# A change to a kernel

A Trainium2 kernel in Tile. Each change is traced through the code before it is run; then its result is given, and at the end why.

## The inputs

From the reference program:

~~~python
D_MODEL = 1024
BATCH = 1
SEQ = 256
DEPTH = 2
DEC_BATCH = 8
DEC_SEQ = 8
PAST_LEN = 2048
PAGE_SIZE = 128
N_EVEN = (DEPTH + 1) // 2
N_ODD = DEPTH // 2
EPS = 1e-6
SGU_CHUNK = 128
SGU_GROUPS = 4
SGU_WIDTH = D_MODEL
SGU_GROUP_DIM = SGU_WIDTH // SGU_GROUPS
RET_HEADS = 4
RET_DK = D_MODEL // 8
RET_DV = D_MODEL // 4
RET_CHUNK = 128
RET_ROPE_BASE = 10000.0
C_HEADS = 16
C_KV_HEADS = 4
C_HEAD_DIM = D_MODEL // C_HEADS
C_GROUP = C_HEADS // C_KV_HEADS
WINDOW = 128
C_ROPE_BASE = 150000.0
N_MEM = 256
MEM_HEADS = 4
MEM_HEAD_DIM = D_MODEL // MEM_HEADS
D_FF = 4 * D_MODEL
EVEN_SPLITS = (SGU_WIDTH, 2 * SGU_WIDTH, 2 * SGU_WIDTH + RET_HEADS * RET_DK,
               2 * SGU_WIDTH + 2 * RET_HEADS * RET_DK,
               2 * SGU_WIDTH + 2 * RET_HEADS * RET_DK + RET_HEADS * RET_DV)
EVEN_IN = 2 * SGU_WIDTH + 2 * RET_HEADS * RET_DK + 2 * RET_HEADS * RET_DV
EVEN_OUT = SGU_WIDTH + RET_HEADS * RET_DV
ODD_IN = (C_HEADS + 2 * C_KV_HEADS) * C_HEAD_DIM
~~~

The reference program's inputs, by name, type and shape:

~~~text
x_prompt: float32 [1, 256, 1024]
x_sample: float32 [8, 8, 1024]
state_ret: float32 [1, 8, 4, 128, 256]
cache_win_k: float32 [1, 8, 128, 4, 64]
cache_win_v: float32 [1, 8, 128, 4, 64]
cache_mem_k: float32 [2, 8, 256, 4, 256]
cache_mem_v: float32 [2, 8, 256, 4, 256]
mem_prompt: float32 [1, 256, 1024]
g_mix: float32 [2, 1024]
w_in_e: float32 [1, 1024, 5120]
sgu_ln_g: float32 [1, 1024]
sgu_ln_b: float32 [1, 1024]
w_spatial: float32 [1, 4, 128, 128]
b_spatial: float32 [1, 4, 128]
w_out_e: float32 [1, 2048, 1024]
w_qkv_o: float32 [1, 1024, 1536]
b_qkv_o: float32 [1, 1536]
sinks: float32 [1, 16]
w_out_o: float32 [1, 1024, 1024]
b_out_o: float32 [1, 1024]
g_cross: float32 [2, 1024]
g_mem: float32 [2, 1024]
w_mq: float32 [2, 1024, 1024]
w_mk: float32 [2, 1024, 1024]
w_mv: float32 [2, 1024, 1024]
w_mo: float32 [2, 1024, 1024]
g_ffn: float32 [2, 1024]
w_up: float32 [2, 1024, 4096]
w_down: float32 [2, 4096, 1024]
g_final: float32 [1024]
~~~

## The kernel

This version passes the check below. Parts that the changes do not touch are left out, as marked.

~~~python
from contextlib import ExitStack
import numpy as np
import concourse.bass as bass
import concourse.tile as tile
from concourse import mybir
from concourse._compat import with_exitstack
F32 = mybir.dt.float32
F32R = mybir.dt.float32r
I32 = mybir.dt.int32
AF = mybir.ActivationFunctionType
ALU = mybir.AluOpType
AXX = mybir.AxisListType.X
PSUM = bass.MemoryType.PSUM
P = 128
NT = 320
NPR = 256
KC = 8
EPS = 1e-6
NEG = -1.0e30
W2 = 5
JF, JS = 11, 5
CV = {}
_o = 0
for _n, _w in (("g_mix0", 8), ("g_cross0", 8), ("g_ffn0", 8), ("g_mix1", 8), ("g_cross1", 8), ("g_ffn1", 8),
               ("g_final", 8), ("g_mem0", 8), ("g_mem1", 8), ("b_qk", 10), ("b_out", 8), ("sink_s", 1),
               ("sink_p", 16), ("zeta", 4), ("zeta_s", 4), ("kmask", 4)):
    CV[_n] = (_o, _w)
    _o += _w
CVW = _o
CE = {}
_o = 0
for _n, _w in (("cos", 320), ("sin", 320), ("dec", 512), ("xi", 512), ("xi_s", 256),
               ("wt", 512), ("wd_s", 256), ("bs", 4 * 136)):
    CE[_n] = (_o, _w)
    _o += _w
CEW = _o
# ... lines 37 to 43 stand in the diff
class InOrder:
    on = False
    def __init__(self, tc, eng):
        self.tc, self.eng = tc, eng
    def __getattr__(self, name):
        f = getattr(self.eng, name)
        def call(*a, **k):
            r = f(*a, **k)
            return self.tc.keep_in_program_order(r) if InOrder.on else r
        return call
def in_order(f, *a):
    InOrder.on = True
    f(*a)
    InOrder.on = False
@with_exitstack
def decoder_step(ctx: ExitStack, tc: tile.TileContext, d, plan):
    nc = tc.nc
    V, A, G, T, S = nc.vector, nc.scalar, nc.gpsimd, nc.tensor, nc.sync
    V, A, G, T = [InOrder(tc, e) for e in (V, A, G, T)]
    pool = ctx.enter_context(tc.tile_pool(name="sb", bufs=1))
    pmm = ctx.enter_context(tc.tile_pool(name="pmm", bufs=1, space=PSUM))
    cnt = [0]
    def sb(shape, tag, bufs=1, dt=F32):
        cnt[0] += 1
        return pool.tile(list(shape), dt, tag=tag, bufs=bufs, name=f"{tag}_{cnt[0]}")
    def bank(kind="mm"):
        cnt[0] += 1
        return pmm.tile([P, 512], F32, tag=kind, bufs=4, name=f"{kind}_{cnt[0]}")
    X = sb([P, KC, NT], "X")
    cv = sb([P, CVW], "cv")
    ident = sb([P, P], "ident")
    ones = sb([P, P], "ones")
    ssq = sb([P, NT], "ssq")
    rsM = sb([P, 2], "rsM")
    RBM = sb([P, NPR], "RBM")
    def cvc(name, i=0, n=1):
        o = CV[name][0] + i
        return cv[:, o:o + n]
    V.memset(ones, 1.0)
    A.dma_start(cv, d["cv"])
    WEIGHTS = ("w_in", "w_out_e", "w_qkv", "w_out_o", "w_mq", "w_mk", "w_mv", "w_mo", "w_up", "w_down")
    EXTRA = {("vc", 0, 0, 0): "HH", ("vc", 0, 0, 1): "HL", ("vc", 0, 1, 0): "HH", ("vc", 0, 1, 1): "HL",
             ("vc", 1, 0, 0): "HH", ("vc", 1, 0, 1): "HL", ("vc", 1, 0, 2): "HH", ("vc", 1, 0, 3): "HL", ("mem",): "k8a"}
    at = [0]
    staged, halves = {}, {}
# ... lines 89 to 94 stand in the diff
                staged[i] = sb([P, 2048], ex)
            else:
                staged[i] = sb([P, KC, NT], ex, 2).rearrange("p c t -> p (c t)")[:, :2048]
            if i > 1:
                S.dma_start(staged[i], d["ws"][i])
        return staged[i]
    def split(i):
        if i >= len(plan) or i in halves or plan[i][0] not in WEIGHTS:
            return
        stage(i)
        halves[i] = []
        for hf in range(2):
            halves[i].append((sb([P, 1024], "whi", 4, F32R), sb([P, 1024], "wlo", 4, F32R)))
            if i > 1:
                split_part(i, hf * 1024, 1024)
    def split_part(i, o, w):
        src = staged[i][:, o:o + w]
        hi, lo = [t[:, o % 1024:o % 1024 + w] for t in halves[i][o // 1024]]
        A.activation(hi, src, AF.Copy)
        V.tensor_tensor(lo, src, hi.bitcast(F32), op=ALU.subtract)
    def nxt(key):
        i = at[0]
        assert plan[i] == key, (plan[i], key)
        at[0] += 1
        t = stage(i)
        staged.pop(i)
        return t
    def weights(key):
        i = at[0]
        assert plan[i] == key, (plan[i], key)
        at[0] += 1
        split(i)
        j = i + 1
        while j < min(i + 3, len(plan)) and plan[j][0] not in WEIGHTS:
            stage(j)
            j += 1
        split(j)
        staged.pop(i, None)
        return halves.pop(i)
    def ahead_of(*keys):
        for key in keys:
            i = plan.index(key)
            stage(i)
            split(i)
    late = []
    def hook(i, *fs, j=7):
        while len(late) <= i:
            late.append([])
        late[i].extend((j, f) for f in fs)
    def due(todo, j0, j1):
# ... lines 145 to 147 left out
    def gemm2(key, ah, al, n, evac, k0=0, nk=KC, serial=False):
# ... lines 149 to 154 left out
        for pr in range(npair):
            ps = [bank(), bank()]
            for j in range(2 * nk):
                k, oc = (j % nk, j // nk) if serial else (j // 2, j % 2)
                o = k * 256 * npair + (2 * pr + oc) * P
# ... lines 160 to 166 left out
                due(todo, 2 * nk * pr + j, 2 * nk * pr + j + 1)
# ... lines 168 to 170 left out
            else:
                evac(ps, pr)
    def gemm_tok(keys, ah, al, stk, nw, evac):
# ... lines 174 to 177 left out
        for key in keys:
            hl = weights(key)
            todo = late.pop(0) if late else []
            for kk in range(kper):
# ... lines 182 to 184 left out
                for tb in range(2):
                    c = slice(tb * P, (tb + 1) * P)
# ... lines 187 to 214 left out
    def rsqrt_into(y, t, shape):
        u = sb(shape, "nw_u", 2)
        V.tensor_scalar(u.bitcast(I32), t.bitcast(I32), 1, None, op0=ALU.logical_shift_right)
        V.tensor_scalar(y.bitcast(I32), u.bitcast(I32), -1.0, float(0x5F3759DF), op0=ALU.mult, op1=ALU.add)
        for _ in range(3):
            V.tensor_tensor(u, y, y, op=ALU.mult)
            V.scalar_tensor_tensor(u, u, -0.5, t, op0=ALU.mult, op1=ALU.mult)
            V.scalar_tensor_tensor(y, u, 1.5, y, op0=ALU.add, op1=ALU.mult)
    def rstd_tok(sq, nb, y, last=None):
# ... lines 224 to 229 left out
        V.tensor_scalar(t, ps[:, :nb], 1.0 / 1024.0, EPS, op0=ALU.mult, op1=ALU.add)
        rsqrt_into(y, t, [P, nb])
    def rstd_feat(nb, y, RB, ncol):
        dg = sb([P, 512], "w2", W2)
        pb = bank("at")
        for j in range(nb):
            w = min(P, ncol - j * P)
            V.tensor_scalar(dg[:, j * P:j * P + w], ident[:, P - w:], y[:, j:j + 1], None, op0=ALU.mult)
        T.matmul(pb[:, :ncol], ones, dg[:, :ncol], start=True, stop=True)
        A.activation(RB, pb[:, :ncol], AF.Copy)
    class Norm:
        def __init__(self, gname, tok=False):
            self.g, self.tok = gname, tok
        def square(self, c):
# ... lines 244 to 248 left out
            if c == KC - 1 and not self.tok:
                V.scalar_tensor_tensor(ssq, ssq, EPS * 1024.0 / P, t, op0=ALU.add, op1=ALU.add)
                return
            e = V if c == KC - 1 else G
            e.tensor_tensor(ssq, ssq, t, op=ALU.add)
        def chunk(self, c, sq=True):
            if c == 0:
                self.h = sb([P, KC, NT], "XH", 1, F32R)
                self.l = sb([P, KC, NT], "XL", 1, F32R)
            g = cvc(self.g, c)
            A.activation(self.h[:, c], X[:, c], AF.Copy, scale=g)
# ... lines 260 to 263 left out
        def finish(self):
            if not self.tok:
                def root():
# ... lines 267 to 271 left out
                    for o in (r, self.RB):
                        V.tensor_tensor(u, r, r, op=ALU.mult)
                        V.scalar_tensor_tensor(u, u, -0.5 / 1024.0, pb, op0=ALU.mult, op1=ALU.mult)
                        V.scalar_tensor_tensor(o, u, 1.5, r, op0=ALU.add, op1=ALU.mult)
# ... lines 276 to 289 left out
    def stacked(nm, t):
        V.tensor_copy(t[:, :, 0:64], nm.h[:, :, NPR:NT].bitcast(F32))
        V.tensor_copy(t[:, :, 64:128], nm.l[:, :, NPR:NT].bitcast(F32))
        return t
    def resid(psl, c0, norm, bias=None):
        for i, ps in enumerate(psl):
            c = c0 + i
            if bias is None:
                V.tensor_tensor(X[:, c], ps[:, :NT], X[:, c], op=ALU.add)
            else:
                V.scalar_tensor_tensor(X[:, c], ps[:, :NT], cvc(bias, c), X[:, c], op0=ALU.add, op1=ALU.add)
            if norm is not None:
                norm.chunk(c)
    def fold_sample(ps, w, top):
        a, b = (slice(64, 128), slice(0, 64)) if top else (slice(0, 64), slice(64, 128))
        lo = sb([P, 512], "w2", W2)
        A.activation(lo[a, :w], ps[b, :w], AF.Copy)
        o = sb([P, 512], "w2", W2)
        V.tensor_tensor(o[a, :w], ps[a, :w], lo[a, :w], op=ALU.add)
        return o[a, :w]
    def out(name, i, src):
        G.dma_start(d[name][i], src)
    zt = [None]
    def new_z():
        zt[0] = sb([P, 2080], "Z")
        G.memset(zt[0], 0.0)
# ... lines 316 to 321 left out
    class Mem:
# ... lines 323 to 329 left out
        def squares(self, c0):
            if c0 == 0:
                self.sm = sb([P, NT], "t2", 1)[:, :NPR]
            for c in range(c0, c0 + 4):
                if c == 0:
                    A.activation(self.sm, self.mt[:, c], AF.Square)
                else:
                    t = sb([P, NT], "sqt", 2)
                    A.activation(t[:, :NPR], self.mt[:, c], AF.Square)
                    V.tensor_tensor(self.sm, self.sm, t[:, :NPR], op=ALU.add)
        def round(self, c0, n):
# ... lines 341 to 344 left out
            for c in range(c0, c0 + n):
                g = cvc(f"g_mem{self.l}", c)
                A.activation(self.mh[:, c, :NPR], mt[:, c], AF.Copy, scale=g)
                V.scalar_tensor_tensor(self.ml[:, c, :NPR], mt[:, c], g, self.mh[:, c, :NPR].bitcast(F32),
                                       op0=ALU.mult, op1=ALU.subtract)
        def mk(self, g):
            if g == 0:
                self.mkT = sb([P, 2048], "k8a").rearrange("p (c t) -> p c t", c=KC)
            def evac(ps):
                for i in range(2):
                    V.tensor_tensor(self.mkT[:, 2 * g + i], ps[i][:, :NPR], RBM, op=ALU.mult)
            gemm2(("w_mk", self.l, g), self.mh, self.ml, NPR, evac)
            if g == 3:
                out("mem_k", self.l, self.mkT.rearrange("p c m -> p (c m)"))
        def mv(self, b):
            if b == 0:
                self.MV = sb([P, 2048], "k8b").rearrange("p (c t) -> p c t", c=2)
            def evac(ps):
                for mc in range(2):
                    A.activation(self.MV[:, mc, b * 512:(b + 1) * 512], ps[mc], AF.Copy, scale=rsM[:, mc:mc + 1])
# ... lines 365 to 367 left out
    class Cross:
        SC = 1.0 / 16.0
        def __init__(self, l, nm, mem, nxt_norm):
            self.l, self.nm, self.mem, self.nn = l, nm, mem, nxt_norm
            self.ss, self.pp, self.sm, self.rr = {}, {}, {}, {}
        def start(self):
            self.QP = sb([P, 3200], "k10")[:, :2048].rearrange("p (c t) -> p c t", c=KC)
            kk = sb([P, 1024], "k4")
# ... lines 376 to 379 left out
        def mq(self, g):
            def evac(ps):
                for i in range(2):
                    c = 2 * g + i
                    for bg in range(2):
                        o = NPR + bg * 32
# ... lines 386 to 388 left out
                    V.tensor_tensor(self.QP[:, c], ps[i][:, :NPR], self.nm.RB[:, :NPR], op=ALU.mult)
            gemm2(("w_mq", self.l, g), self.nm.h, self.nm.l, NT, evac)
        def kc(self, hp, b):
            if b == 0:
                self.ss[hp] = bank("at")
            kt = nxt(("kc", self.l, hp, b)).rearrange("p (h g c m) -> p h g c m", h=2, g=2, c=2)
            for dc in range(2):
                for h2 in range(2):
                    for bg in range(2):
                        r0 = h2 * 64 + bg * 32
                        T.matmul(self.ss[hp][r0:r0 + 32, :256],
                                 zcols(2 * (2 * hp + h2) + dc, bg, b), kt[:, h2, bg, dc],
# ... lines 401 to 409 left out
        def sample_softmax(self, hp):
            self.rr[hp] = sb([P, 1], "c_rr", 2)
            self.softmax(self.ss[hp][:, :256].unsqueeze(1), self.ps_s[:, hp:hp + 1], self.rr[hp], 1)
        def sample_tr(self, hp):
            tp = bank("at")
            for mc in range(2):
                T.transpose(tp[:, mc * P:(mc + 1) * P], self.ps_s[:, hp, mc * P:(mc + 1) * P], ident)
            for mc in range(2):
                for h2 in range(2):
                    for bg in range(2):
                        o = mc * P + h2 * 64 + bg * 32
                        V.tensor_copy(zdiag((2 * hp + h2) * 2 + mc, bg),
                                      tp[:, o:o + 32].rearrange("p (b t) -> p b t", b=4))
        def s1(self, n, hp):
            sp = bank("at")
            for h2 in range(2):
                h = 2 * hp + h2
                for dc in range(2):
                    T.matmul(sp[:, h2 * 256:(h2 + 1) * 256], self.QP[:, 2 * h + dc, n * P:(n + 1) * P],
# ... lines 429 to 431 left out
            self.softmax(sp.rearrange("p (h m) -> p h m", h=2), pp, sm, 2)
# ... lines 433 to 435 left out
        def s2(self, n, hp):
            pp = self.pp.pop((n, hp))
            tp = bank("at")
            for h2 in range(2):
                for mc in range(2):
                    T.transpose(tp[:, (h2 * 2 + mc) * P:(h2 * 2 + mc + 1) * P], pp[:, h2, mc * P:(mc + 1) * P], ident)
            A.activation(self.PT[:, 2 * hp:2 * hp + 2, :, n * P:(n + 1) * P],
                         tp.rearrange("p (h c q) -> p h c q", h=2, c=2), AF.Copy)
# ... lines 444 to 457 left out
        def pv(self, hp):
# ... lines 459 to 461 left out
            tp = bank("at")
            for dc in range(2):
                T.transpose(tp[:, dc * P:(dc + 1) * P], self.ot[:, hp, dc * P:(dc + 1) * P], ident)
            for h2 in range(2):
                h = 2 * hp + h2
                for dc in range(2):
                    c = 2 * h + dc
                    po = bank("at")
                    for mc in range(2):
                        T.matmul(po[:, :NPR], self.mem.MV[:, mc, c * P:(c + 1) * P], self.PT[:, h, mc],
                                 start=(mc == 0), stop=(mc == 1))
                    A.activation(self.OH[:, c, :NPR], po[:, :NPR], AF.Copy)
                    V.tensor_tensor(self.OL[:, c, :NPR], po[:, :NPR], self.OH[:, c, :NPR].bitcast(F32), op=ALU.subtract)
            c = slice(4 * hp, 4 * hp + 4)
            oh, ol = [t[:, c, NPR:NT].rearrange("p (h d) t -> p h d t", h=2) for t in (self.OH, self.OL)]
            tv = tp[:, :256].rearrange("p (d h t) -> p h d t", d=2, h=2)
            A.activation(oh, tv, AF.Copy)
            V.tensor_tensor(ol, tv, oh.bitcast(F32), op=ALU.subtract)
        def mo(self, kh, g):
            nn = self.nn if kh == 1 else None
            gemm2(("w_mo", self.l, kh, g), self.OH, self.OL, NT,
                  lambda ps, pr: resid(ps, 4 * g + 2 * pr, nn), k0=4 * kh, nk=4)
    def cross(l, nm, mem, nn, ahead):
        c = Cross(l, nm, mem, nn)
# ... lines 486 to 545 left out
        nn.finish()
    def mlp(l, nm, nn, hook=None):
        HQ = {}
        def up(q):
# ... lines 550 to 552 left out
            for g in range(4):
                def evac(ps, i0=0, g=g):
                    for i in range(len(ps)):
# ... lines 556 to 560 left out
                        A.activation(hh[:, c], s, AF.Copy)
                        V.tensor_tensor(hl[:, c], s, hh[:, c].bitcast(F32), op=ALU.subtract)
                gemm2(("w_up", l, q * 4 + g), nm.h, nm.l, NT, evac, serial=(g == 3))
        def down(q):
            hh, hl = HQ.pop(q)
            for g in range(4):
                gemm2(("w_down", l, q, g), hh, hl, NT,
                      lambda ps, i=0, g=g: resid(ps, 2 * g + i, nn if q == 3 else None),
# ... lines 569 to 586 left out
    def part(i, o, w):
        S.dma_start((st0, st1)[i][:, o:o + w], d["ws"][i][:, o:o + w])
    def rows(c, n):
        S.dma_start(X[:, c:c + n], d["x"][:, c * NT:(c + n) * NT])
# ... lines 591 to 601 left out
    S.dma_start(ident, d["ident"])
# ... lines 603 to 611 left out
    def squares():
        A.activation(ssq, X[:, 0], AF.Square)
        for c in range(1, KC):
            t = sb([P, NT], "t1", 3)
            A.activation(t, X[:, c], AF.Square)
            V.tensor_tensor(ssq, ssq, t, op=ALU.add)
        for i in range(2):
            V.tensor_copy(ssd[:, i * 64:i * 64 + 64], ssq[:, NPR:NT])
# ... lines 620 to 632 left out
    S.dma_start(ce[:, :640], d["ce"][:, :640])
# ... lines 634 to 636 left out
    def rs_second():
        nm.RB = sb([P, NT], "RB", 2)
        rstd_feat(3, nm.rs, nm.RB, NT)
        for n in ("cos", "sin"):
# ... lines 641 to 645 left out
    for qk in range(2):
        for g in range(2):
            def evac(ps, qk=qk, g=g):
                for i in range(2):
                    sw = sb([P, NT], "t0", 2)
                    A.activation(sw[0:64], ps[i][64:128, :NT], AF.Copy)
                    A.activation(sw[64:128], ps[i][0:64, :NT], AF.Copy)
                    a = sb([P, NT], "t1", 3)
                    V.tensor_tensor(a, ps[i][:, :NT], cec("cos"), op=ALU.mult)
                    V.tensor_tensor(sw, sw, cec("sin"), op=ALU.mult)
                    V.tensor_tensor(QK[:, qk * 4 + 2 * g + i], a, sw, op=ALU.add)
# ... lines 657 to 666 left out
            if qk == 1 and g == 0:
                S.dma_start(ce[:, 640:], d["ce"][:, 640:])
# ... lines 669 to 671 left out
    G.affine_select(out=wt, in_=wt, pattern=[[0, 4], [1, P]], compare_op=ALU.is_ge, fill=0.0,
                    base=0, channel_multiplier=-1)
    G.affine_select(out=wts, in_=wts, pattern=[[0, 4], [1, 64]], compare_op=ALU.is_ge, fill=0.0,
# ... lines 675 to 685 left out
    S.dma_start(decs, d["dec_s"])
    kz = [va[:, 2048:2560], vr[:, 2048:2560], kb8[64:128, 1280:1792]]
    qxi = cec("xi").rearrange("p (h t) -> p h t", h=4)
    def ret_scores():
        for n in range(2):
            sp = bank("at")
            for h in range(4):
                c = slice(n * P, (n + 1) * P)
                T.matmul(sp[:, h * P:(h + 1) * P], Kf[:, h, c], Qf[:, h, c], start=True, stop=True)
            V.tensor_tensor(scT[n], sp, cec("dec"), op=ALU.mult)
        sp = bank("at")
        for h in range(4):
            T.matmul(sp[64:128, h * 64:(h + 1) * 64], Kf[:, h, NPR:NT], Qf[:, h, NPR:NT], start=True, stop=True)
        V.tensor_tensor(scS, sp[64:128, :256], decs, op=ALU.mult)
        V.tensor_tensor(qxi, Qf[:, :, P:2 * P], qxi, op=ALU.mult)
        xis = cec("xi_s").rearrange("p (h t) -> p h t", h=4)
        for h in range(4):
            for bg in range(2):
                o = bg * 32
                V.tensor_tensor(zdiag(h, bg), Qf[:, h, NPR + o:NPR + o + 32].rearrange("p (b t) -> p b t", b=4),
                                xis[:, h, o:o + 32].rearrange("p (b t) -> p b t", b=4), op=ALU.mult)
    def ret_kz():
        for n in range(3):
            r = slice(0, P) if n < 2 else slice(64, P)
            o = n * P if n < 2 else NT - P
            tp = bank("at")
            for h in range(4):
                T.transpose(tp[:, h * P:(h + 1) * P], Kf[:, h, o:o + P], ident)
            for h in range(4):
                V.tensor_scalar(kz[n][:, h * P:(h + 1) * P], tp[r, h * P:(h + 1) * P],
# ... lines 716 to 718 left out
    for blk in range(2):
# ... lines 720 to 730 left out
        if blk == 0:
            S.dma_start(lngb.rearrange("p a c -> p (a c)"), d["lngb"])
# ... lines 733 to 736 left out
    def layer_norm():
# ... lines 738 to 740 left out
        V.tensor_scalar(lt, ag[:, :, 1], EPS, None, op0=ALU.add)
        rsqrt_into(lr, lt, [P, 3])
        for tb in range(3):
# ... lines 744 to 746 left out
            V.scalar_tensor_tensor(vt, vt, lr[:w, tb:tb + 1], lngb[:w, 1], op0=ALU.mult, op1=ALU.add)
        G.dma_start(d["sgu_v"], VA[2])
# ... lines 749 to 752 left out
    def ret_o(n, hp):
        po = bank("at")
        for h2 in range(2):
            h = 2 * hp + h2
            oc = po[:, h2 * 256:(h2 + 1) * 256]
# ... lines 758 to 761 left out
        ret_rms([po[:, 0:256], po[:, 256:512]], (n, hp))
    def ret_rms(parts, key):
# ... lines 764 to 769 left out
        V.tensor_scalar(tt[:, :k], ssx[:, :k], 1.0 / 256.0, EPS, op0=ALU.mult, op1=ALU.add)
# ... lines 771 to 775 left out
    def ret_tr(n, hp):
# ... lines 777 to 779 left out
        tp = bank("at")
        for i in range(2):
            for ec in range(2):
                o = (i * 2 + ec) * P
                T.transpose(tp[:, o:o + P], oo[:, i, ec * P:(ec + 1) * P], ident)
        if n < 2:
            A.activation(ON[0][:, hp * 4:hp * 4 + 4, n * P:(n + 1) * P], tp.rearrange("p (c t) -> p c t", c=4), AF.Copy)
        else:
            for i in range(2):
                A.activation(ON[0][:, i * 4:i * 4 + 4, NPR:NT].rearrange("p (h c) t -> p h c t", h=2),
                             tp[:, i * 256:(i + 1) * 256].rearrange("p (c h t) -> p h c t", c=2, h=2), AF.Copy)
    def ret_state(n, hp):
# ... lines 792 to 796 left out
        if n == 0:
            A.activation(ST[:, 2 * hp:2 * hp + 2], psn.rearrange("p (h e) -> p h e", h=2), AF.Copy)
        else:
            for h2 in range(2):
                h = 2 * hp + h2
                V.scalar_tensor_tensor(ST[:, h], ST[:, h], float(decay[h] ** 128), psn[:, h2 * 256:(h2 + 1) * 256],
                                       op0=ALU.mult, op1=ALU.add)
            if hp == 1:
                G.dma_start(d["ret_p"], ST.rearrange("p h e -> p (h e)"))
    pos = [None, None]
    stk = {}
    def ret_stack(j):
        if j == 0:
            stk["k"] = sb([P, 1024], "k4", 1, F32R).rearrange("p (g e) -> p g e", g=2)
            stk["v"] = sb([P, 2048], "k8a", 1, F32R).rearrange("p (g e) -> p g e", g=2)
            src, dst = kz[2], stk["k"]
        else:
            c = slice((j - 1) * 512, j * 512)
# ... lines 815 to 817 left out
        A.activation(hi, src, AF.Copy)
        V.tensor_tensor(lo, src, hi.bitcast(F32), op=ALU.subtract)
        for bg in range(2):
            r = slice(32 * bg, 32 * bg + 32)
            for q in range(4):
# ... lines 823 to 825 left out
                else:
                    A.activation(dst[32 * q:32 * q + 32, bg], x[r].bitcast(F32), AF.Copy)
# ... lines 828 to 847 left out
    def ret_upd(i, bg):
        st, km = kms[i], kms.pop((i, bg))
        for hp in range(2):
# ... lines 851 to 855 left out
            for h2 in range(2):
                h = 2 * hp + h2
                V.scalar_tensor_tensor(st[:, bg, h], st[:, bg, h], float(decay[h] ** 8),
                                       psn[:, h2 * 256:(h2 + 1) * 256], op0=ALU.mult, op1=ALU.add)
        G.dma_start(d["ret_s"][bg * 4 + i], st[:, bg].rearrange("p h e -> p (h e)"))
# ... lines 861 to 880 left out
    for blk in range(2):
        def evac(ps, blk=blk):
            cs = slice(blk * 512, (blk + 1) * 512)
            for tb in range(2):
                A.activation(VR[tb][:, cs], ps[tb], AF.Copy, scale=nm.rs[:, tb:tb + 1])
# ... lines 886 to 891 left out
    for g in range(4):
        def evac(ps, i0=0, g=g):
            for i in range(len(ps)):
# ... lines 895 to 901 left out
                T.matmul(mp[:, NPR:NT], kb8[:, c * P:(c + 1) * P], wts[:, g], start=True, stop=True)
                mix = sb([P, NT], "t2", 1)
                V.tensor_tensor(mix[:, :NPR].rearrange("p (n t) -> p n t", n=2),
                                mp[:, :NPR].rearrange("p (n t) -> p n t", n=2),
                                bsx[:, g:g + 1, 0:P].to_broadcast([P, 2, P]), op=ALU.add)
                V.tensor_tensor(mix[:, NPR:NT].rearrange("p (n t) -> p n t", n=8),
                                mp[:, NPR:NT].rearrange("p (n t) -> p n t", n=8),
                                bsx[:, g:g + 1, P:P + 8].to_broadcast([P, 8, 8]), op=ALU.add)
                V.tensor_tensor(z, z, mix, op=ALU.mult)
                A.activation(AHh[:, c], z, AF.Copy)
# ... lines 912 to 920 left out
    hook(5, lambda: rstd_feat(2, rsM, RBM, NPR), j=13)
    BH = sb([P, KC, NT], "HH", 2, F32R)
    BL = sb([P, KC, NT], "HL", 2, F32R)
    for g in range(4):
        def evac(ps, i0=0, g=g):
            for i in range(len(ps)):
# ... lines 927 to 931 left out
                A.activation(BH[:, c], z, AF.Copy)
# ... lines 933 to 947 left out
    co = cst1[:, :COW]
    A.dma_start(co, d["co"])
    def coc(name):
        o, w = CO[name]
        return co[:, o:o + w]
    XS = stacked(nm, sb([P, KC, P], "k4", 1, F32R))
    QA = sb([P, 3200], "k10").rearrange("p (c t) -> p c t", c=10)
    QAv = QA.rearrange("p (g f) t -> p g f t", f=2)
    cosw, sinw = coc("cos"), coc("sin")
    m1 = coc("m1")
    VW = cst1[:, COW:COW + 768].rearrange("p (b c) -> p b c", b=3)
    bv = coc("bv")
    def qk_group(g):
        def evac(ps):
# ... lines 962 to 968 left out
            V.scalar_tensor_tensor(p, za, ba, cosw, op0=ALU.add, op1=ALU.mult)
            V.scalar_tensor_tensor(q, zb, bb, sinw, op0=ALU.add, op1=ALU.mult)
# ... lines 971 to 973 left out
            V.scalar_tensor_tensor(p, za, ba, sinw, op0=ALU.add, op1=ALU.mult)
            V.scalar_tensor_tensor(q, zb, bb, cosw, op0=ALU.add, op1=ALU.mult)
            V.tensor_tensor(QA[:, 2 * g + 1], p, q, op=ALU.add)
# ... lines 977 to 980 left out
    def sink_softmax(s, nh, mx, nsk, sk, sums, per):
# ... lines 982 to 989 left out
        if per:
            V.tensor_tensor(es, nm_, sk, op=ALU.add)
# ... lines 992 to 994 left out
        V.tensor_tensor(sums, sums, es, op=ALU.add)
        V.reciprocal(sums, sums)
        for h in range(nh):
            V.tensor_scalar(s[:, h], s[:, h], sums[:, h:h + 1], None, op0=ALU.mult)
    us, up_, uo = {}, {}, {}
    def w1(n, gp, tag):
        gs = range(4) if n == 0 else (2 * gp, 2 * gp + 1)
        kw = 512 // len(gs)
        sp = [bank("at") for _ in range(4)]
        for j, g in enumerate(gs):
            for f in range(2):
                for kv in range(4):
                    r = slice(32 * kv, 32 * kv + 32)
                    T.matmul(sp[kv][:, j * kw:(j + 1) * kw], QAv[r, g, f, n * P:(n + 1) * P], QA[r, 8 + f, :kw],
                             start=(f == 0), stop=(f == 1))
        big = sb([P, 2080 if tag == "Z" else 2048], tag)
        msk = m1[:, P:256] if n == 0 else m1
        nh = len(gs)
        for kv in range(4):
            s = big[:, kv * 512:(kv + 1) * 512].rearrange("p (h k) -> p h k", k=kw)
            mx = sb([P, nh], "w_mx", 4)
            for j in range(nh):
                V.tensor_tensor_reduce(out=s[:, j], in0=sp[kv][:, j * kw:(j + 1) * kw], in1=msk, op0=ALU.add,
                                       op1=ALU.max, scale=1.0, scalar=NEG, accum_out=mx[:, j:j + 1])
            sums = sb([P, nh], "w_sm", 4)
            i0 = CV["sink_p"][0] - CV["sink_s"][0] + kv * 4 + gs[0]
            sink_softmax(s, nh, mx, nsink[:, i0:i0 + nh], cvc("sink_p", kv * 4 + gs[0], nh), sums, True)
            us[n, gp, kv] = s
    def w2f(n, gp, kv):
        s = us.pop((n, gp, kv))
        tp = bank("at")
        pt = sb([P, 512], "w2", W2)
        for j in range(4):
            if n == 0:
                T.transpose(tp[:, j * P:(j + 1) * P], s[:, j], ident)
            else:
                T.transpose(tp[:, j * P:(j + 1) * P], s[:, j % 2, (j // 2) * P:(j // 2 + 1) * P], ident)
        A.activation(pt, tp, AF.Copy)
        up_[n, gp, kv] = pt
    def w3(n, gp, pr):
        po = bank("at")
        ng = 4 if n == 0 else 2
        w = ng * P
        pts = [up_.pop((n, gp, 2 * pr + i)) for i in range(2)]
        for kb in range(n + 1):
            for i in range(2):
                k = 2 * pr + i
                T.matmul(po[i * 64:i * 64 + 64, :w], VW[:, kb, k * 64:(k + 1) * 64], pts[i][:, kb * w:(kb + 1) * w],
                         start=(kb == 0), stop=(kb == n))
        src = po[:, :w].rearrange("p (g q) -> p g q", g=ng)
        c0 = pr * 4 + 2 * gp
        oh = OH[:, c0:c0 + ng, n * P:(n + 1) * P]
        A.activation(oh, src, AF.Copy)
# ... lines 1048 to 1055 stand in the diff
                r = slice(32 * kv, 32 * kv + 32)
                G.tensor_copy(qb[r, f, :, kv].rearrange("p b (g t) -> p b g t", g=4),
# ... lines 1058 to 1110 stand in the diff
                         ptc[:, b, pr * 64:(pr + 1) * 64], start=False, stop=(b == 7))
            for k2 in range(2):
                ro = slice(k2 * 64, k2 * 64 + 64)
                src = po[ro].rearrange("p (b k g t) -> p k g b t", b=8, k=2, g=4)[:, k2]
                oh = OH[ro, pr * 4:pr * 4 + 4, NPR:NT].rearrange("p g (b t) -> p g b t", b=8)
                ol = OL[ro, pr * 4:pr * 4 + 4, NPR:NT].rearrange("p g (b t) -> p g b t", b=8)
                A.activation(oh, src, AF.Copy)
                V.tensor_tensor(ol, src, oh.bitcast(F32), op=ALU.subtract)
    qk_group(4)
    def evac(ps):
        for tb in range(2):
# ... lines 1122 to 1127 stand in the diff
        G.dma_start(d["wv_p"], VW[:, 1])
        G.dma_start(d["wv_n"], VW[64:128, 2])
    gemm_tok([("w_qkv", 5)], nm.h, nm.l, XS, 256, evac)
    hook(2, lambda: w1(1, 0, "k8b"), j=9)
    hook(3, lambda: w2f(1, 0, 0), lambda: w2f(1, 0, 1), j=9)
    hook(4, lambda: w3(1, 0, 0), lambda: w2f(1, 0, 2), lambda: w2f(1, 0, 3), rows_out, j=3)
    hook(4, lambda: w1(0, 0, "Z"), j=13)
    hook(5, lambda: w3(1, 0, 1), ws_prep, j=5)
    hook(6, lambda: w2f(0, 0, 0), lambda: w2f(0, 0, 1), j=3)
    hook(6, lambda: w3(0, 0, 0), lambda: w2f(0, 0, 2), lambda: w2f(0, 0, 3), j=13)
    hook(7, lambda: w3(0, 0, 1), j=3)
    hook(7, lambda: w1(1, 1, "k8b"), j=9)
    for g in range(4):
        qk_group(g)
    for g in range(4):
        mem1.mk(g)
    hook(0, lambda: ws_scores(0), j=5)
    hook(1, lambda: w2f(1, 1, 0), lambda: w2f(1, 1, 1), j=1)
    hook(1, lambda: w3(1, 1, 0), lambda: w2f(1, 1, 2), lambda: w2f(1, 1, 3), lambda: ws_scores(1), j=9)
    hook(2, lambda: w3(1, 1, 1), lambda: ws_tr(0))
    hook(3, lambda: ws_tr(1), j=3)
    hook(3, ws_pv, j=11)
    mem1.mv(0)
    mem1.mv(1)
    new_z()
    nc1 = Norm("g_cross1")
    hook(0, lambda: ahead_of(("vc", 1, 0, 0), ("vc", 1, 0, 1)))
    for g in range(4):
        gemm2(("w_out_o", g), OH, OL, NT, lambda ps, i=0, g=g: resid(ps, 2 * g + i, nc1, "b_out"),
              serial=(g == 3))
    nc1.finish()
    nf = Norm("g_ffn1")
    cross(1, nc1, mem1, nf, True)
    class Final:
        def chunk(self, c):
            if c == 0:
                self.Y = sb([P, 3200], "k10")[:, :2560].rearrange("p (c t) -> p c t", c=8)
                self.eps = sb([P, 1], "eps")
                V.memset(self.eps, EPS)
            if c < KC - 1:
                Norm.square(self, c)
                if c == 0:
                    A.activation(warm, ssq[:, 0:1], AF.Sqrt)
            else:
                self.last = sb([P, NT], "sqt", 2)
                A.activation(self.last, X[:, c], AF.Square)
            A.activation(self.Y[:, c], X[:, c], AF.Copy, scale=cvc("g_final", c))
    fin = Final()
    mlp(1, nf, fin)
    ps = bank("at")
    tp = [[bank(kind) for _ in range(3)] for kind in ("at", "mm")]
    def turn(c):
        for j in range(3):
            o = min(j * P, NT - P)
            T.transpose(tp[c // 4][j][:, (c % 4) * P:(c % 4 + 1) * P], fin.Y[:, c, o:o + P], ident)
# ... lines 1183 to 1194 left out
    V.tensor_scalar(tt, ps[:, :3], 1.0 / 1024.0, EPS, op0=ALU.mult, op1=ALU.add)
    V.reciprocal(rs, rs)
    V.tensor_tensor(u, rs, rs, op=ALU.mult)
    V.scalar_tensor_tensor(u, u, -0.5, tt, op0=ALU.mult, op1=ALU.mult)
    V.scalar_tensor_tensor(rs, u, 1.5, rs, op0=ALU.add, op1=ALU.mult)
    yo = sb([P, CSW], "cst")[:, :3072].rearrange("p (b c) -> p b c", b=3)
    for j in range(3):
        w = min(P, NT - j * P)
        r = slice(P - w, P)
        V.tensor_scalar(yo[r, j, :512], tp[0][j][r], rs[r, j:j + 1], None, op0=ALU.mult)
        A.activation(yo[r, j, 512:], tp[1][j][r], AF.Copy, scale=rs[r, j:j + 1])
        S.dma_start(d["y"][j * P:j * P + w, :512], yo[r, j, :512])
        S.dma_start(d["y"][j * P:j * P + w, 512:], yo[r, j, 512:])
def _plan():
# ... lines 1209 to 1235 left out
    p += mqk(0)
    for b in range(2):
        p += [("w_mk", 0, 2 * b), ("w_mk", 0, 2 * b + 1)] + [(("kc", 0, b, 2 - 2 * b + i)) for i in range(2)]
    p += [("w_mv", 0, 0, 0), ("w_mv", 0, 0, 1), ("kc", 0, 1, 2), ("kc", 0, 1, 3)]
    p += [("w_mv", 0, 1, 0), ("w_mv", 0, 1, 1)] + [("vc", 0, 0, b) for b in range(4)]
    p += mo(0) + mlp(0)
    p += [("w_qkv", 4), ("w_qkv", 5), ("w_qkv", 0), ("w_qkv", 1), ("w_qkv", 2), ("w_qkv", 3)]
    p += [("w_mk", 1, g) for g in range(4)] + [("w_mv", 1, 0, 0), ("wk",), ("w_mv", 1, 0, 1), ("w_mv", 1, 1, 0),
                                               ("w_mv", 1, 1, 1), ("wv",)]
    p += [("w_out_o", g) for g in range(4)] + mqk(1) + [("kc", 1, 0, 2), ("kc", 1, 0, 3)] + [("kc", 1, 1, b) for b in range(4)]
    p += [("vc", 1, 0, b) for b in range(4)] + mo(1) + mlp(1)
    return p
def _fm(x):
    n, dm = x.shape
    return np.ascontiguousarray(x.T.reshape(dm // P, P, n).transpose(1, 0, 2))
def _vec(g):
    return g.reshape(-1, P).T
def _rope(half, base, pos):
    inv = (np.float64(base) ** (-(np.arange(half, dtype=np.float32) / np.float32(half)).astype(np.float64))).astype(np.float32)
    ang = (pos.astype(np.float32)[:, None] * inv[None, :]).astype(np.float32).astype(np.float64)
    return np.cos(ang).T, np.sin(ang).T
def _consts():
    f = np.float32
    pos = np.concatenate([np.arange(256), np.tile(2048 + np.arange(8), 8)])
    c, s = _rope(64, 10000.0, pos)
    ce = {"cos": np.concatenate([c, c]), "sin": np.concatenate([-s, s])}
    c, s = _rope(32, 150000.0, pos)
    co = {"cos": np.tile(c, (4, 1)), "sin": np.tile(s, (4, 1))}
    gam = 1.0 - 2.0 ** (-5.0 - np.arange(4))
    ks = 128.0 ** -0.5
    i = np.arange(128)
    df = i[None, :] - i[:, None]
    dec = np.where(df >= 0, gam[:, None, None] ** np.maximum(df, 0)[None], 0.0) * ks
    ce["dec"] = dec.transpose(1, 0, 2).reshape(128, 512)
    t8 = np.arange(8)
    d8 = t8[None, :] - t8[:, None]
    dec8 = np.where(d8 >= 0, gam[:, None, None] ** np.maximum(d8, 0)[None], 0.0) * ks
    ds = np.zeros((128, 4, 64))
    for b in range(8):
        ds[b * 8:b * 8 + 8, :, b * 8:b * 8 + 8] = dec8.transpose(1, 0, 2)
    ce["dec_s"] = ds.reshape(128, 256)[:64]
    xi = gam[:, None] ** (i + 1.0)[None]
    ce["xi"] = np.tile(xi.reshape(1, 512), (128, 1))
    xs = np.tile(gam[:, None] ** (t8 + 1.0)[None], (1, 8))
    ce["xi_s"] = np.tile(xs.reshape(1, 256), (128, 1))
    zeta = (gam[None] ** (127.0 - i)[:, None]) * ks
    zs = np.zeros((128, 4))
    zs[64:] = np.tile(gam[None] ** (7.0 - t8)[:, None], (8, 1)) * ks
    km = np.zeros((128, 4))
    km[i, (i % 32) // 8] = 1.0
    k = np.arange(256)
# ... lines 1287 to 1299 stand in the diff
    d32 = np.arange(32)
    cols = []
    for g in range(4):
        for hf in range(2):
            cols += [(kv * 4 + g) * 64 + hf * 32 + d32 for kv in range(4)]
    for hf in range(2):
        cols += [1024 + kv * 64 + hf * 32 + d32 for kv in range(4)]
    cols.append(1280 + np.arange(256))
    return np.concatenate(cols)
def _out_rows():
    d64 = np.arange(64)
    return np.concatenate([((2 * pr + k2) * 4 + g) * 64 + d64 for pr in range(2) for g in range(4) for k2 in range(2)])
def _pack(plan, a):
    ws = np.empty((len(plan), P, 2048), np.float32)
    qkv = a["w_qkv_o"][0][:, _qkv_cols()]
    woo = a["w_out_o"][0][_out_rows()]
    def fm2(w, g):
        return w[:, g * 256:(g + 1) * 256].reshape(8, P, 256).transpose(1, 0, 2).reshape(P, 2048)
    def tok(w, c0, kh):
        return w[kh * 512:(kh + 1) * 512, c0:c0 + 512].reshape(4, P, 512).transpose(1, 0, 2).reshape(P, 2048)
    for i, key in enumerate(plan):
        n = key[0]
        if n == "w_in":
            w = a["w_in_e"][0]
            r = tok(w, key[2], key[3]) if key[1] == "tok" else fm2(w, key[2] // 256)
        elif n == "w_out_e":
            r = fm2(a["w_out_e"][0][key[1] * 1024:(key[1] + 1) * 1024], key[2])
        elif n == "w_qkv":
            r = fm2(qkv, key[1])
        elif n == "w_out_o":
            r = fm2(woo, key[1])
        elif n == "w_mv":
            r = tok(a["w_mv"][key[1]], key[2] * 512, key[3])
        elif n == "w_down":
            r = fm2(a["w_down"][key[1]][key[2] * 1024:(key[2] + 1) * 1024], key[3])
        elif n == "w_mo":
            r = tok(a["w_mo"][key[1]], key[3] * 512, key[2])
        elif n in ("w_mk", "w_mq", "w_up"):
            r = fm2(a[n][key[1]], key[2])
        elif n == "mem":
            r = _fm(a["mem_prompt"][0]).reshape(P, 2048)
        elif n == "kc":
            _, l, hp, b = key
            t = a["cache_mem_k"][l][b::4, :, 2 * hp:2 * hp + 2]
            r = t.reshape(2, 256, 2, 2, P).transpose(4, 2, 0, 3, 1).reshape(P, 2048)
        elif n == "vc":
            _, l, hp, b = key
            t = a["cache_mem_v"][l][b::4, :, 2 * hp:2 * hp + 2]
            r = t.reshape(2, 2, P, 2, 256).transpose(2, 3, 0, 1, 4).reshape(P, 2048)
        elif n == "state":
            r = a["state_ret"][0][key[1]::4].transpose(2, 0, 1, 3).reshape(P, 2048)
        elif n == "wk":
            r = a["cache_win_k"][0].reshape(8, P, 4, 2, 32).transpose(2, 4, 3, 0, 1).reshape(P, 2048)
        elif n == "wv":
            r = a["cache_win_v"][0].transpose(1, 0, 2, 3).reshape(P, 2048)
        ws[i] = r
    return ws
def kernel(**inputs):
# ... lines 1358 to 1361 left out
    ce, co, zeta, zs, km = _consts()
    wsp = a["w_spatial"][0]
    ce["wt"] = wsp.transpose(2, 0, 1).reshape(P, 512)
# ... lines 1365 to 1367 left out
    ce["wd_s"] = w8.reshape(P, 256)
    bsp = a["b_spatial"][0]
    ce["bs"] = np.tile(np.concatenate([bsp, bsp[:, :8]], 1).reshape(1, -1), (P, 1))
    cols = _qkv_cols()
    bq = a["b_qkv_o"][0]
    co["bv"] = np.tile(bq[1280:][None], (P, 1))
# ... lines 1374 to 1380 left out
    x = np.concatenate([a["x_prompt"][0], a["x_sample"].reshape(64, 1024)])
    arrays = {
        "x": _fm(x).reshape(P, KC * NT),
        "cv": np.concatenate([cv[n] for n in CV], 1),
        "ce": np.concatenate([ce[n] for n in CE], 1),
        "co": np.concatenate([co[n] for n in CO], 1),
        "ident": np.eye(P, dtype=f),
        "dec_s": ce.pop("dec_s"),
        "lngb": np.tile(np.concatenate([a["sgu_ln_g"][0], a["sgu_ln_b"][0]])[None], (P, 1)),
# ... lines 1390 to 1394 left out
    plan = _plan()
    nc = bacc.Bacc("TRN2", target_bir_lowering=False, num_devices=1)
    d = {n: nc.dram_tensor(n, v.shape, F32, kind="ExternalInput").ap() for n, v in arrays.items()}
    d["ws"] = nc.dram_tensor("ws", (len(plan), P, 2048), F32, kind="ExternalInput").ap()
    for n, s in outs.items():
        d[n] = nc.dram_tensor("o_" + n, s, F32, kind="ExternalOutput").ap()
    with tile.TileContext(nc) as tc:
        decoder_step(tc, d, plan)
    arrays["ws"] = _pack(plan, a)
    res = run_bass_kernel_spmd(nc, [arrays], core_ids=[0]).results[0]
    o = {n: np.asarray(res["o_" + n]).reshape(s) for n, s in outs.items()}
    y = o["y"]
    mk = o["mem_k"].reshape(2, P, KC, 256).transpose(0, 3, 2, 1).reshape(2, 1, 256, 4, 256)
    mv = o["mem_v"].reshape(2, P, 2, 1024).transpose(0, 2, 1, 3).reshape(2, 1, 256, 4, 256)
    rp = o["ret_p"].reshape(P, 4, 256).transpose(1, 0, 2)[None, None]
    rs = o["ret_s"].reshape(8, P, 4, 256).transpose(0, 2, 1, 3)[None]
    sv = o["sgu_v"].reshape(1, 8, 8, 4, 256)
    def unrot(t):
        n = t.shape[2]
        return t.reshape(4, 32, 2, n).transpose(3, 0, 2, 1).reshape(n, 4, 64)
    wkp = unrot(o["wk_p"])[None, None]
    wvp = o["wv_p"].reshape(1, 1, P, 4, 64)
    wks = np.empty((1, 8, P, 4, 64), f)
    wks[0, :, :120] = o["wk_s"].reshape(4, 32, 2, 8, 120).transpose(3, 4, 0, 2, 1).reshape(8, 120, 4, 64)
    wks[0, :, 120:] = unrot(o["wk_n"]).reshape(8, 8, 4, 64)
    wvs = np.empty((1, 8, P, 4, 64), f)
    wvs[0, :, :120] = o["wv_s"].transpose(1, 0, 2).reshape(8, 120, 4, 64)
    wvs[0, :, 120:] = o["wv_n"].reshape(8, 8, 4, 64)
    c = np.ascontiguousarray
    return (c(y[:256])[None], c(y[256:]).reshape(8, 8, 1024), c(mk), c(mv), c(rp), c(rs), c(sv), c(wkp), c(wvp), wks, wvs)
~~~

## The check

Each version is built for the chip and then run in the instruction-level simulator with its race detector on. The run must end, and the outputs must be finite and agree with the reference within bounds. A version can fail by a data race, a semaphore race, a deadlock, NaN or inf, wrong values, a read of memory that it has not written, or a refusal by the build. The simulator fills memory that was never written with NaN and refuses most reads of bytes that still belong to an earlier tile. Tile gives a tile its slot at its first write; tiles of one tag take their slots in the order in which the code first writes them, while other ready work may be reordered; a deadlock over slots is found when the kernel is built.

## Change 1, to the kernel above

~~~diff
--- before.py
+++ after.py
@@ -37,7 +37,7 @@
 CSW = max(CEW, 3072)
 CO = {}
 _o = 0
-for _n, _w in (("cos", 320), ("sin", 320), ("m1", 256), ("ms_c", 128), ("ms_n", 512), ("bv", 256)):
+for _n, _w in (("cos", 320), ("sin", 320), ("m1", 256), ("ms_c", 136), ("dm", 64), ("bv", 256)):
     CO[_n] = (_o, _w)
     _o += _w
 COW = _o
@@ -89,6 +89,11 @@
     def stage(i):
         if i not in staged:
             ex = EXTRA.get(plan[i])
+            if plan[i] == ("wk",):
+                staged[i] = sb([P, 2176], "Z")
+                S.dma_start(staged[i].rearrange("p (a s) -> p a s", a=16)[:, :, :P],
+                            d["ws"][i].rearrange("p (a s) -> p a s", a=16))
+                return staged[i]
             if ex is None:
                 staged[i] = sb([P, 2048], "stage", 3)
             elif ex == "k8a":
@@ -1048,8 +1053,8 @@
         V.tensor_tensor(OL[:, c0:c0 + ng, n * P:(n + 1) * P], src, oh.bitcast(F32), op=ALU.subtract)
     sm_ = {}
     def ws_prep():
-        qb = sb([P, KC, NT], "XH").rearrange("p a c -> p (a c)")[:, :2048]
-        qb = qb.rearrange("p (f b k x) -> p f b k x", f=2, b=8, k=4)
+        qx = sb([P, KC, NT], "XH").rearrange("p a c -> p (a c)")
+        qb = qx[:, :2048].rearrange("p (f b k x) -> p f b k x", f=2, b=8, k=4)
         G.memset(qb, 0.0)
         for f in range(2):
             for kv in range(4):
@@ -1058,53 +1063,59 @@
                               QAv[r, 0:4, f, NPR:NT].rearrange("p g (b t) -> p b g t", b=8))
         xl = sb([P, KC, NT], "XL").rearrange("p a c -> p (a c)")
         sm_["qb"] = qb
-        sm_["sw"] = xl[:, :1536].rearrange("p (b k) -> p b k", b=8)
-        sm_["ptc"] = xl[:, 1536:2560].rearrange("p (b k) -> p b k", b=8)
-        sm_["ptn"] = sb([P, 1024], "k4")[64:128].rearrange("p (b k) -> p b k", b=8)
+        ptn = sb([P, 1024], "k4").rearrange("p (b k) -> p b k", b=8)
+        G.memset(ptn, 0.0)
+        sm_["sw"] = xl[:, :1088].rearrange("p (b k) -> p b k", b=8)
+        sm_["ptc"] = xl[:, 1088:2112].rearrange("p (b k) -> p b k", b=8)
+        sm_["ptn"] = ptn
+        sm_["new"] = qx[:, 2048:].rearrange("p (b k) -> p b k", b=8)
     def ws_scores(half):
         qb, sw = sm_["qb"], sm_["sw"]
         if half == 0:
             sm_["kt"] = nxt(("wk",)).rearrange("p (f b s) -> p f b s", f=2, b=8)
             G.dma_start(d["wk_s"], sm_["kt"][:, :, :, 8:P])
         kt = sm_["kt"]
-        msn = coc("ms_n").rearrange("p (b k) -> p b k", b=8)
-        msc = coc("ms_c")
+        if half == 0:
+            A.activation(kt[:, :, :, P:], QAv[:, 4, :, NPR:NT].rearrange("p f (b t) -> p f b t", b=8), AF.Copy)
         for bp in range(2 * half, 2 * half + 2):
             sp = bank("at")
             for b2 in range(2):
                 b = 2 * bp + b2
                 for f in range(2):
                     lq = qb[:, f, b].rearrange("p k x -> p (k x)")
-                    T.matmul(sp[:, b2 * 192:b2 * 192 + P], lq, kt[:, f, b], start=(f == 0), stop=(f == 1))
-                for f in range(2):
-                    lq = qb[:, f, b].rearrange("p k x -> p (k x)")
-                    T.matmul(sp[:, b2 * 192 + P:b2 * 192 + 192], lq, QAv[:, 4, f, NPR:NT], start=(f == 0), stop=(f == 1))
-            spv = sp[:, :384].rearrange("p (b k) -> p b k", b=2)
-            V.tensor_tensor(sw[:, 2 * bp:2 * bp + 2, 0:P], spv[:, :, 0:P],
-                            msc.unsqueeze(1).to_broadcast([P, 2, P]), op=ALU.add)
-            V.tensor_tensor(sw[:, 2 * bp:2 * bp + 2, P:192], spv[:, :, P:192], msn[:, 2 * bp:2 * bp + 2], op=ALU.add)
+                    T.matmul(sp[:, b2 * 136:(b2 + 1) * 136], lq, kt[:, f, b], start=(f == 0), stop=(f == 1))
+            V.tensor_tensor(sw[:, 2 * bp:2 * bp + 2], sp[:, :272].rearrange("p (b k) -> p b k", b=2),
+                            coc("ms_c").unsqueeze(1).to_broadcast([P, 2, 136]), op=ALU.add)
         mx = sb([P, 4], "w_mx", 4)
         sums = sb([P, 4], "w_sm", 4)
         s = sw[:, 4 * half:4 * half + 4]
         V.tensor_reduce(mx, s, axis=AXX, op=ALU.max)
         sink_softmax(s, 4, mx, nsink[:, 0:1], cvc("sink_s"), sums, False)
+        hb = slice(4 * half, 4 * half + 4)
+        V.tensor_tensor(sm_["new"][:, hb].rearrange("p b (c t) -> p b c t", c=8),
+                        s[:, :, P:].unsqueeze(2).to_broadcast([P, 4, 8, 8]),
+                        coc("dm").rearrange("p (b c) -> p b c", b=8)[:, hb].unsqueeze(3).to_broadcast([P, 4, 8, 8]),
+                        op=ALU.mult)
     def ws_tr(q4):
         sw, ptc, ptn = sm_["sw"], sm_["ptc"], sm_["ptn"]
         tp = bank("at")
         tn = bank("at")
         for j in range(4):
-            b = q4 * 4 + j
-            T.transpose(tp[:, j * P:(j + 1) * P], sw[:, b, 0:P], ident)
-            T.transpose(tn[:, j * P:(j + 1) * P], sw[:, b, 64:192], ident)
+            T.transpose(tp[:, j * P:(j + 1) * P], sw[:, q4 * 4 + j, 0:P], ident)
+        for j in range(2):
+            b = q4 * 4 + 2 * j
+            T.transpose(tn[:, j * P:(j + 1) * P], sm_["new"][:, b:b + 2].rearrange("p b k -> p (b k)"), ident)
         A.activation(ptc[:, q4 * 4:q4 * 4 + 4], tp.rearrange("p (b x) -> p b x", b=4), AF.Copy)
-        V.tensor_copy(ptn[:, q4 * 4:q4 * 4 + 4], tn[64:128].rearrange("p (b x) -> p b x", b=4))
+        for par in range(2):
+            r = slice(64 * par, 64 * par + 64)
+            V.tensor_copy(ptn[r, q4 * 4 + par:q4 * 4 + par + 3:2], tn[r, :256].rearrange("p (b x) -> p b x", b=2))
     def ws_pv():
         ptc, ptn = sm_["ptc"], sm_["ptn"]
         vt = nxt(("wv",)).rearrange("p (b c) -> p b c", b=8)
         G.dma_start(d["wv_s"], vt[8:P])
         for pr in range(2):
             po = bank("at")
-            T.matmul(po.rearrange("p (b x) -> p b x", b=8), VW[64:128, 2, pr * P:(pr + 1) * P],
+            T.matmul(po.rearrange("p (b x) -> p b x", b=8), VW[:, 2, pr * P:(pr + 1) * P],
                      ptn[:, :, pr * 64:(pr + 1) * 64], start=True, stop=False)
             for b in range(8):
                 T.matmul(po[:, b * 64:(b + 1) * 64], vt[:, b, pr * P:(pr + 1) * P],
@@ -1122,6 +1133,7 @@
             V.scalar_tensor_tensor(VW[:, tb], ps[tb][:, :256], nm.rs[:, tb:tb + 1], bv, op0=ALU.mult, op1=ALU.add)
         fs = fold_sample(ps[2], 256, True)
         V.scalar_tensor_tensor(VW[64:128, 2], fs, nm.rs[64:128, 2:3], bv[64:128], op0=ALU.mult, op1=ALU.add)
+        A.activation(VW[0:64, 2], VW[64:128, 2], AF.Copy)
     def rows_out():
         G.dma_start(d["wk_p"], QA[:, 8:10, P:2 * P])
         G.dma_start(d["wk_n"], QA[:, 8:10, NPR:NT])
@@ -1287,13 +1299,8 @@
     dist = (i[:, None] + 128) - k[None]
     co["m1"] = np.where((dist >= 0) & (dist < 128), 0.0, NEG)
     t = (i % 8)[:, None]
-    co["ms_c"] = np.where(i[None] > t, 0.0, NEG)
-    nn = np.arange(64)
-    mn = np.full((128, 8, 64), NEG)
-    for b in range(8):
-        ok = (nn[None] // 8 == b) & (nn[None] % 8 <= t)
-        mn[:, b][ok] = 0.0
-    co["ms_n"] = mn.reshape(128, 512)
+    co["ms_c"] = np.concatenate([np.where(i[None] > t, 0.0, NEG), np.where(t8[None] <= t, 0.0, NEG)], 1)
+    co["dm"] = np.tile(np.eye(8).reshape(1, 64), (128, 1))
     return {n: v.astype(f) for n, v in ce.items()}, {n: v.astype(f) for n, v in co.items()}, \
         zeta.astype(f), zs.astype(f), km.astype(f)
 def _qkv_cols():
~~~

### Trace

1. The hunks, in order.
- `CO`: `ms_c` grows to 136 columns, `ms_n` (512) goes, `dm` (64) arrives.
- `stage`: `wk` goes to tag "Z" as [P, 2176] with rows of 136 instead of tag "stage".
- `ws_prep`: keeps the whole XH tile as `qx`; `sw` is 8×136, `ptc` moves, `ptn` is a full-height "k4" tile with a memset, and `new` is the tail of XH.
- `ws_scores`: a ScalarE copy appends the new keys to `kt`; one 136-column score group per batch; a VectorE multiply fills `new`.
- `ws_tr`: two transposes into `tn` instead of four; two half-height copies into `ptn`.
- `ws_pv`: contraction over 128 partitions of `VW[:, 2]`.
- The `VW` evacuation: a copy from partitions 64–127 to 0–63.
- `_consts`: the new `ms_c` and `dm`.

2. Constants. The old width is 320+320+256+128+512+256 = 1792; the new is 320+320+256+136+64+256 = 1352. `VW` starts at `COW` and takes 768 columns, ending at 2120 instead of 2560, inside `CSW` = 3232. The array `"co"` is concatenated by the names in `CO`, and `_consts` fills `ms_c` as 128×128 beside 128×8, which is 136, and `dm` as 128×64. `t8` is defined earlier as `np.arange(8)`. Names and widths agree.

3. Who holds "Z" when `wk` is staged? The look-ahead in `weights` stops at the first key in `WEIGHTS`, so `("w_mk", 1, 3)` does not reach `wk`; the call for `("w_mv", 1, 0, 0)` does. The last "Z" tile before that is `w1(0, 0, "Z")`, run in hook 4, which is `mk(0)`. The four qk groups take hooks 0–3 and the `mk` calls 4–7. Its readers are `w2f(0, 0, 0..3)` in hook 6, all within `mk(2)`. The order of first writes is therefore `w1`, `wk`, `new_z`. The `wk` DMA waits for transposes traced earlier, and they need nothing from a later load on the sync queue. `new_z()` is traced after `mv(1)`, and the last reader of `kt` is `ws_scores(1)` in the second call of `mv(0)`. No cycle forms.

4. Does the load match the reading? The destination view is `a=16`, 136 per row, `[:, :, :P]`; the source is 16 rows of 128. `nxt(("wk",))` returns the 2176-wide tile, and `f=2, b=8` gives s = 136. `wk_s` still takes columns 8 to 127. Columns 128–135 come from `A.activation(kt[:, :, :, P:], QAv[:, 4, :, NPR:NT]...)`, [P, 2, 8, 8] on both sides, in half 0 before any matmul. For b = 7, f = 1 the row starts at 15·136 = 2040 and ends at 2176, the last element. The ScalarE write and the output DMA touch different columns, and Tile makes the matmuls wait for both writers.

5. Scores. For bp = 0 the two groups take columns 0–135 and 136–271 of one bank; each closes with f = 1 before the next starts. By the Trainium skill's PSUM page, `first_mm` clears bits over the bank and not data, so batch 0's finished sums survive batch 1's start. The add reads 272 columns as [P, 2, 136] with one PSUM input. `sw` has 8·136 = 1088 columns, `ptc` runs 1088–2111, and XL has 2560. The mask admits a new key s when s ≤ t, and cross-batch keys are no longer present. Lines 982–989 of the softmax are left out; its printed loop goes by `s[:, h]`, and the callers already use several widths.

6. Is `new` filled everywhere and legally shaped? XH holds 2560, so `qx[:, 2048:]` is 512 = 8×64. For half 0, `hb` is 0–3, output [P, 4, 8, 8]; in0 has steps 136, 0, 1 and in1 has 8, 1, 0. That is three free dimensions, within the three-dimensional `tensor_tensor` patterns the Trainium skill's page on DVE operands names. All 64 columns of each batch are written: the weights where c = b, finite values times zero elsewhere. Half 1 fills 4–7. This equals the old masked softmax columns.

7. Transposes. For q4 = 1, j = 1, b = 6: `new[:, 6:8]` is 128 contiguous columns, and `tn` rows 0–63 hold batch 6, rows 64–127 batch 7. For par = 1 the slice 5:8:2 names batches 5 and 7, matching j = 0, 1 in `tn[64:128, :256]`. Each copy keeps its partition start, 0 or 64. The half of `ptn` not copied for a batch holds the memset zero. No unwritten byte remains.

8. The memset brings the first write of `ptn` forward to `ws_prep` in hook 5. Could another "k4" tile come in between? The printed "k4" tiles are `stk["k"]`, `XS` and `kk` in `Cross.start`. `XS` is last used in `gemm_tok([("w_qkv", 5)], ...)`, before hook 5; `kk` follows `mv(1)`. Hidden lines of `Mem` are not judged; the printed order leaves no tile between.

9. XH is now read until `ws_tr(1)` in `mv(1)`. The next XH tile is `nc1.h`, first written in the evacuation of `w_out_o`, after `ws_pv`. The release closes that.

10. Value product. `A.activation(VW[0:64, 2], VW[64:128, 2], AF.Copy)` follows the write of the upper half; both starts are quadrant starts. The matmul contracts 128 rows, where row k holds token k mod 64, and `ptn` for batch b is nonzero only in half b mod 2. Each token counts once. It covers all 512 columns with `start=True`, and the later matmuls add with `start=False`. `wv_n` still reads the upper half.

11. Space. Only "Z" grows: 2080 to 2176 floats, 384 bytes per partition. The large printed tags alone come near the 208 KiB usable, and hidden tags prevent an exact total, so a build refusal cannot be excluded; nothing printed shows one.

12. The riskiest new access is the `wk` load into "Z". The hook order closes it: `w2f(0, 0, 3)` before the staging and `ws_scores(1)` before `new_z()`. The new algebra reproduces the old sums, with every byte written before its read. The forecast is a pass, with the unsummed space as the main residue.

Verdict before the run: it passes the check (chance of passing: 85 in 100).

### Result

The version passed the check. It also gave the right result on a Trainium2 chip.

## Why change 1 passed

A near version failed with a data race:

~~~text
PsumBankConflict: PSUM bank conflict (core 0): PE WRITE(at_1165_7496) and the earlier PE WRITE(at_1165_7496) both use PSUM bank 5, partitions 0-31, and nothing orders them: the earlier instruction is PE instruction #4534 and engine PE is only synchronized with PE instructions through #4521. PSUM collision: two Tensor Engine matmuls from different row tiles (stationary operands at SBUF partitions 0 and 64, tiling mode 64x128) write the same PSUM bank quadrant (partitions 0-127 and 0-127) without ordering. The PE array runs different row tiles of one tiling mode concurrently; on trn2 this is NRT error 1004 (PSUM_COLLISION) at 4 or more fp32 columns per matmul and silently wrong sums at 1-2 col [cut]
~~~

From that version to this one (the hunks that bear on the fault; one other is left out):

~~~diff
--- before.py
+++ after.py
@@ -1064,9 +1064,10 @@
         xl = sb([P, KC, NT], "XL").rearrange("p a c -> p (a c)")
         sm_["qb"] = qb
-        k4 = sb([P, 1024], "k4")
+        ptn = sb([P, 1024], "k4").rearrange("p (b k) -> p b k", b=8)
+        G.memset(ptn, 0.0)
         sm_["sw"] = xl[:, :1088].rearrange("p (b k) -> p b k", b=8)
         sm_["ptc"] = xl[:, 1088:2112].rearrange("p (b k) -> p b k", b=8)
-        sm_["ptn"] = k4[:, :512].rearrange("p (b k) -> p b k", b=4)
-        sm_["new"] = k4[:, 512:].rearrange("p (b k) -> p b k", b=8)
+        sm_["ptn"] = ptn
+        sm_["new"] = qx[:, 2048:].rearrange("p (b k) -> p b k", b=8)
     def ws_scores(half):
         qb, sw = sm_["qb"], sm_["sw"]
@@ -1106,5 +1107,7 @@
             T.transpose(tn[:, j * P:(j + 1) * P], sm_["new"][:, b:b + 2].rearrange("p b k -> p (b k)"), ident)
         A.activation(ptc[:, q4 * 4:q4 * 4 + 4], tp.rearrange("p (b x) -> p b x", b=4), AF.Copy)
-        V.tensor_copy(ptn[:, q4 * 2:q4 * 2 + 2], tn[:, :256].rearrange("p (b x) -> p b x", b=2))
+        for par in range(2):
+            r = slice(64 * par, 64 * par + 64)
+            V.tensor_copy(ptn[r, q4 * 4 + par:q4 * 4 + par + 3:2], tn[r, :256].rearrange("p (b x) -> p b x", b=2))
     def ws_pv():
         ptc, ptn = sm_["ptc"], sm_["ptn"]
@@ -1113,8 +1116,6 @@
         for pr in range(2):
             po = bank("at")
-            for par in range(2):
-                r = slice(64 * par, 64 * par + 64)
-                T.matmul(po.rearrange("p (b c x) -> p c b x", b=4, c=2)[:, par], VW[r, 2, pr * P:(pr + 1) * P],
-                         ptn[r, :, pr * 64:(pr + 1) * 64], start=True, stop=False)
+            T.matmul(po.rearrange("p (b x) -> p b x", b=8), VW[:, 2, pr * P:(pr + 1) * P],
+                     ptn[:, :, pr * 64:(pr + 1) * 64], start=True, stop=False)
             for b in range(8):
                 T.matmul(po[:, b * 64:(b + 1) * 64], vt[:, b, pr * P:(pr + 1) * P],
~~~

The place where it could most easily have broken is the new-value product in `ws_pv`. The near version looped `for par in range(2)` with `r = slice(64 * par, 64 * par + 64)`, so two 64-row matmuls with stationary `VW[r, 2, ...]` at partitions 0 and 64 wrote one `po` bank. Its message names exactly this: PE writes to `at_1165_7496`, bank 5, row tiles 0 and 64, tiling mode 64x128, with nothing ordering them. The message and the PSUM page of the Trainium skill give the rule: different row tiles may not write one bank quadrant at the same time. Disjoint columns do not help.

Now one matmul takes all 128 rows of `VW[:, 2, ...]`. `G.memset(ptn, 0.0)` zeroes the tile and the two half-height copies fill only the right half for each batch, so each token counts once. In `ws_pv`, the kernel before the change had only one 64-row matmul per `po` bank, at `VW[64:128, 2, ...]`.

The near version also gave both matmuls `start=True`. By the PSUM page the second would clear the first's bits, and the `start=False` matmuls would overwrite the even batches' new-token terms (not run). The passing version issues one `start=True` over all 512 columns.

The trace in hindsight. Step 10 decided it: it found that one 128-row contraction counts each token once and that one `start=True` covers all 512 columns. It never asked about row tiles, the hazard that the near version hit, so the closing is partial; step 12 ranked the `wk` load as riskiest instead.

Step 3 is false in "the second call of `mv(0)`": there is one `mem1.mv(0)`, and `ws_scores(1)` falls under its second weight key. The order it concludes stands.

Steps 3, 5, 8 and 11 lean partly on left-out lines: the hook handling in `gemm2`, the softmax body, `Mem`, and the space total. The result settles the doubts of step 11 on space and step 8 on "k4".

To carry over. When a contraction is split by partition halves, check whether matmuls whose stationary operands start at different row tiles write one PSUM bank quadrant, and whether a second `start=True` clears bits an open group needs; one full-height matmul over zero-padded rows avoids both.
